# A change to a kernel

A Trainium2 kernel in Tile. Each change is traced through the code before it is run; then its result is given, and at the end why.

## The inputs

From the reference program:

~~~python
D_MODEL = 1024
BATCH = 1
SEQ = 256
DEPTH = 1
D_MIX = D_MODEL
LRU_WIDTH = D_MIX // 4
LRU_BLOCKS = 4
LRU_CONV = 4
LRU_C = 8.0
HG_HEADS = 4
HG_DK = 64
HG_DV = 64
HG_CHUNK = 64
ATT_HEADS = 8
ATT_HD = 64
MOBA_BLOCK = 256
MOBA_TOPK = 3
Q_BLOCK = 64
D_FF = 4 * D_MODEL
EPS = 1e-6
NEG = -1e30
TINY = 1e-30
SPLITS = (LRU_WIDTH, LRU_WIDTH,
          HG_HEADS * HG_DK, HG_HEADS * HG_DK, HG_HEADS * HG_DV, HG_HEADS * HG_DV,
          ATT_HEADS * ATT_HD, ATT_HEADS * ATT_HD, ATT_HEADS * ATT_HD)
D_IN = sum(SPLITS)
D_OUT_CAT = LRU_WIDTH + HG_HEADS * HG_DV + ATT_HEADS * ATT_HD
GLA_HEADS = 4
GLA_DK = 128
GLA_DV = 256
GLA_RANK = 16
GLA_TAU = 16.0
GLA_CHUNK = 64
GLA_QK = GLA_HEADS * GLA_DK
GLA_V = GLA_HEADS * GLA_DV
SGU_GROUPS = 8
SGU_CH = D_MODEL // SGU_GROUPS
SGU_W = SGU_GROUPS * SGU_CH
SGU_CHUNK = 128
PEER_HEADS = 8
PEER_NKEYS = 128
PEER_NEXP = PEER_NKEYS * PEER_NKEYS
PEER_DQ = 256
PEER_TOPK = 16
PEER_BLOCK = 128
IN_WIDTH = sum(IN_SIZES)
def setup_inputs(seed=0):
    out = dict(first_inputs(seed))
    for name, value in second_inputs(seed + 1).items():
        if name != "x":
            out[name + "_2"] = value
    return out
def setup_inputs(seed=0):
    import zlib
    import numpy as np
    out = dict(_drawn_inputs(seed))
    spreads = {}
    factors = {'lru_ba': 8.0,
     'lru_bx': 8.0,
     'hg_norm_w': 4.724,
     'lru_out_norm': 2.936,
     'b_ada_2': 4.011,
     'norm1_w_2': 8.0,
     'b_alpha_2': 8.0,
     'gla_norm_w_2': 8.0,
     'sgu_ln_w_2': 8.0,
     'sgu_ln_b_2': 8.0,
     'sgu_b_2': 8.0,
     'norm2_w_2': 8.0,
     'peer_w_q_2': 8.0,
     'peer_keys1_2': 8.0,
     'peer_keys2_2': 8.0,
     'peer_down_2': 8.0,
     'peer_up_2': 8.0,
     'final_norm_w_2': 2.818}
    for name, (base, spread) in spreads.items():
        noise = np.random.default_rng([zlib.crc32(name.encode()), seed]).standard_normal(out[name].shape)
        drawn = base * np.exp(spread * noise) if base else spread * noise
        out[name] = __import__('jax').numpy.asarray(drawn.astype(out[name].dtype))
    for name, factor in factors.items():
        out[name] = (out[name] * factor).astype(out[name].dtype)
    return out
~~~

## The kernel

This version passes the check below. Parts that the changes do not touch are left out, as marked.

~~~python
import math
from contextlib import ExitStack
import concourse.bass as bass
import concourse.tile as tile
from concourse import mybir
from concourse._compat import with_exitstack
F32 = mybir.dt.float32
F32R = mybir.dt.float32r
I32 = mybir.dt.int32
U32 = mybir.dt.uint32
AF = mybir.ActivationFunctionType
ALU = mybir.AluOpType
AX = mybir.AxisListType
PSUM = bass.MemoryType.PSUM
D = 1024
T = 256
P = 128
EPS = 1e-6
TINY = 1e-30
NPAIR = 64
NFIRST = 20
NSTORE = 44
# ... lines 23 to 31 left out
ROW = {"nf": 0, "glan": 1, "slw": 2, "slb": 3, "bg1": 4, "bg2": 5, "fn": 6}
@with_exitstack
def tile_kernel(ctx: ExitStack, tc: tile.TileContext, x, win, wout, ff1, ff2, wada, win2, walr, wout2, wq,
                down, up, gates, wau, sguw, keys, cols, rows, out):
    nc = tc.nc
    V, A, G, E, S = nc.vector, nc.scalar, nc.gpsimd, nc.tensor, nc.sync
    cp = ctx.enter_context(tc.tile_pool(name="cp", bufs=1))
    sp = ctx.enter_context(tc.tile_pool(name="sp", bufs=1))
    sm = ctx.enter_context(tc.tile_pool(name="sm", bufs=4))
# ... lines 41 to 43 left out
    def bank(name, tag="st"):
        return psm.tile([P, 512], F32, tag=tag, name=name)
    def work(name):
        return bank(name, "wk")
# ... lines 48 to 50 left out
    xpool = cx.enter_context(tc.tile_pool(name="xpool", bufs=1))
    xs = xpool.tile([P, 2, D], F32, name="xs")
    xr = x.rearrange("(a p) d -> p a d", p=P)
    for tt in range(2):
# ... lines 55 to 57 left out
    def col(name, i=0, n=1):
        o = COL[name][0] + i
        return colt[:, o:o + n]
    it = cp.tile([P, P], I32, name="it")
    G.iota(it, pattern=[[1, P]], base=0, channel_multiplier=0)
    isd = cp.tile([P, P], I32, name="isd")
    G.iota(isd, pattern=[[0, P]], base=0, channel_multiplier=1)
    xo = cp.tile([P, P], I32, name="xo")
    V.tensor_tensor(xo, it, isd, op=ALU.bitwise_xor)
    gt = cp.tile([P, P], F32, name="gt")
    V.tensor_tensor(gt, it, isd, op=ALU.is_gt)
    ident = cp.tile([P, P], F32, name="ident")
# ... lines 70 to 89 stand in the diff
            S.dma_start(raw, src)
        hi = sp.tile([P, 1024], F32R, name="whi", tag="whi", bufs=3)
# ... lines 92 to 97 stand in the diff
        hh, hl = h
        for k in range(8):
            E.matmul(po, wh[:, k], hh[:, k], start=(k == 0), stop=False)
            E.matmul(po, wh[:, k], hl[:, k], start=False, stop=False)
            E.matmul(po, wl[:, k], hh[:, k], start=False, stop=(k == 7))
    def mm_n(pos, w, h, k0, first, last):
        wh, wl = (a.rearrange("p (k n) -> p k n", k=2) for a in w)
        hh, hl = h
        for k in range(2):
            for tt in range(2):
                ts = slice(tt * P, (tt + 1) * P)
                f, l = first and k == 0, last and k == 1
                E.matmul(pos[tt], hh[:, k0 + k, ts], wh[:, k], start=f, stop=False)
                E.matmul(pos[tt], hh[:, k0 + k, ts], wl[:, k], start=False, stop=False)
                E.matmul(pos[tt], hl[:, k0 + k, ts], wh[:, k], start=False, stop=l)
    hhi = cp.tile([P, 8, T], F32R, name="hhi")
    hlo = cp.tile([P, 8, T], F32R, name="hlo")
    H = (hhi, hlo)
    def split(src, hi, lo, scale=None):
        if scale is None:
            A.activation(hi, src, AF.Copy)
            V.tensor_sub(lo, src, hi.bitcast(F32))
# ... lines 120 to 152 stand in the diff
                    split(pt[:, a], hhi[:, k], hlo[:, k], scale[:, k:k + 1])
                else:
                    tm = wp.tile([P, T], F32, name="tm", tag="tm", bufs=2)
                    V.tensor_scalar(tm, pt[:, a], scale[:, k:k + 1], shift[:, k:k + 1],
                                    op0=ALU.mult, op1=ALU.add)
                    split(tm, hhi[:, k], hlo[:, k])
    def last_n(px, srcs, ks, hs):
        ws = [tuple(a.rearrange("p (k n) -> p k n", k=2) for a in w) for w in srcs]
        hh, hl = hs
        for tt in range(2):
            ts = slice(tt * P, (tt + 1) * P)
            for n in range(2):
                wh, wl = ws[n]
                for k in range(2):
                    E.matmul(px[n][tt], hh[:, ks + k, ts], wh[:, k], start=False, stop=False)
                    E.matmul(px[n][tt], hh[:, ks + k, ts], wl[:, k], start=False, stop=False)
# ... lines 169 to 201 stand in the diff
        R = w1.tile([P, T], F32, name="R")
        A.activation(R, prr[:, 0:T], AF.Copy)
        RB = R[:, None, :].to_broadcast([P, 2, T])
# ... lines 205 to 211 left out
        bd = w1.tile([P, P], F32, name="bd")
        V.tensor_scalar(bd, xo, 64.0, None, op0=ALU.is_lt)
        rel = w1.tile([P, 3, P], F32, name="rel")
        for i, b in enumerate((0, P, 0)):
            G.iota(rel[:, i], pattern=[[-1, P]], base=b, channel_multiplier=1,
                   allow_small_or_imprecise_dtypes=True)
            if b == 0:
                G.affine_select(out=rel[:, i], in_=rel[:, i], pattern=[[-1, P]], compare_op=ALU.is_ge,
                                fill=3e32, base=0, channel_multiplier=1)
        cmask = w1.tile([P, 2 * T], F32, name="cmask")
        V.memset(cmask, 1.0)
        V.memset(cmask.rearrange("p (c i) -> p c i", i=64)[:, :, 0:1], 0.0)
# ... lines 224 to 230 stand in the diff
        lbr = w1.tile([P, 2], F32, name="lbr")
        V.reciprocal(lbr, lbe)
# ... lines 233 to 239 left out
        V.tensor_scalar(lbm, lbv, TINY, None, op0=ALU.max)
# ... lines 241 to 244 left out
        V.tensor_scalar(den, ab, 2.0, None, op0=ALU.add)
# ... lines 246 to 257 left out
        V.tensor_scalar(nl, col("lam", 0, 2), -1.0, 0.0, op0=ALU.mult, op1=ALU.max)
        m2sp = w1.tile([P, 2], F32, name="m2sp")
        V.scalar_tensor_tensor(m2sp, pl, 2.0, nl, op0=ALU.mult, op1=ALU.add)
# ... lines 261 to 269 stand in the diff
                mm_t(v[:, a], chunk(win[i + a]), H)
            return v
        zf = w1.tile([P, 2, T], F32, name="zf")
        V.tensor_tensor(zf, tpair(0, "pzf"), RB, op=ALU.mult)
        sf = w1.tile([P, 2, T], F32, name="sf")
# ... lines 275 to 280 stand in the diff
        A.activation(qs, zq, AF.Sigmoid)
        V.tensor_mul(qs, qs, zq)
# ... lines 283 to 292 left out
        qe = w1.tile([P, 2, T], F32, name="qe")
        G.tensor_tensor(qe, qs, eb, op=ALU.mult)
# ... lines 295 to 299 left out
        G.tensor_tensor(kd, kd, kT, op=ALU.mult)
# ... lines 301 to 341 left out
        G.tensor_scalar(gy, gy, 0.044715, 1.0, op0=ALU.mult, op1=ALU.add)
        G.tensor_tensor(gy, gy, yy, op=ALU.mult)
        A.activation(gy, gy, AF.Tanh, scale=math.sqrt(2.0 / math.pi))
        V.scalar_tensor_tensor(gy, gy, 1.0, yy, op0=ALU.add, op1=ALU.mult)
        th = w1.tile([P, 2, 2, T], F32, name="th")
        for w_ in range(2):
# ... lines 348 to 359 left out
        V.scalar_tensor_tensor(aa, t2, 1.0, rd, op0=ALU.add, op1=ALU.mult)
        V.memset(aa[:, 1, 0:1], 0.0)
        A.activation(t2, t2, AF.Sqrt, scale=-1.0)
# ... lines 363 to 369 left out
        V.scalar_tensor_tensor(hl_, hl_, 0.5, gy, op0=ALU.mult, op1=ALU.mult)
# ... lines 371 to 376 left out
        V.tensor_scalar(rl, pv[:, 0:T], 1.0 / T, EPS, op0=ALU.mult, op1=ALU.add)
        A.activation(rl, rl, AF.Sqrt)
        V.reciprocal(rl, rl)
        yhi = w1.tile([P, 8, T], F32R, name="yhi")
        ylo = w1.tile([P, 8, T], F32R, name="ylo")
# ... lines 382 to 389 stand in the diff
        for i in range(2):
            V.tensor_tensor(ka[:, 2 * i:2 * i + 2], tpair(16 + 2 * i, "zck"), RB, op=ALU.mult)
        asum = w1.tile([P, 2, 8], F32, name="asum")
        def att_s(h):
            e, hf = divmod(h, 2)
            r = slice(64 * hf, 64 * hf + 64)
            pc = bank("psc")[:, 0:384].rearrange("p (a l) -> p a l", a=3)
            E.matmul(pc[:, 0], qa[r, e, 0:P], ka[r, e, 0:P], start=True, stop=True)
            E.matmul(pc[:, 1:3], qa[r, e, P:T], ka[r, e, :], start=True, stop=True)
            sc = w1.tile([P, 3, P], F32, name="sc", tag="sc", bufs=3)
            V.scalar_tensor_tensor(sc, rel, -(2.0 ** -(h + 1)), pc, op0=ALU.mult, op1=ALU.add)
            mx = sm.tile([P, 2], F32, name="mx")
            V.tensor_reduce(mx[:, 0:1], sc[:, 0], axis=AX.X, op=ALU.max, negate=True)
# ... lines 403 to 408 stand in the diff
            pT = w1.tile([P, 3, P], F32, name="pT", tag="pT", bufs=8)
            if h % 2:
                V.tensor_copy(pT, pq)
            else:
                A.activation(pT, pq, AF.Copy)
            return pT
        def att_v(h, pT):
            hs = slice(h * 64, h * 64 + 64)
# ... lines 417 to 432 stand in the diff
        for tt in range(2):
            for e in range(2):
                E.transpose(pk[:, tt, e * P:e * P + P], kd[:, e, tt * P:tt * P + P], ident)
        V.tensor_copy(kdn, pk)
        po = work("po")
        pov = po.rearrange("p (a c) -> p a c", a=2)
        first = True
        for e in range(2):
            for tt in range(2):
                for hf in range(2):
                    h = 2 * e + hf
                    E.matmul(pov[:, tt, h * 64:h * 64 + 64], att[hf][:, 2 * e + tt], vb[:, tt, h * 64:h * 64 + 64],
# ... lines 445 to 468 stand in the diff
        V.tensor_reduce(ss8, o2, axis=AX.X, op=ALU.add)
        v8 = sm.tile([P, 8], F32, name="v8")
        V.tensor_scalar(v8, ss8, 1.0 / 64, EPS, op0=ALU.mult, op1=ALU.add)
        r8 = rsqrt(v8, 8)
# ... lines 473 to 475 left out
        pt = work("pyb").rearrange("p (a t) -> p a t", a=2)
        for e in range(2):
            for tt in range(2):
                E.transpose(pt[:, e, tt * P:tt * P + P], gb[:, tt, e * P:e * P + P], ident)
        split(pt, yhi[:, 2:4], ylo[:, 2:4], col("hgn"))
        pn = [acc("zcv0"), acc("zcv1")]
        for kp in range(4):
# ... lines 483 to 490 stand in the diff
        oa = w1.tile([P, 2, 512], F32, name="oa")
        for tt in range(2):
# ... lines 493 to 503 stand in the diff
            for a in range(2):
                j = 2 * i + a
                split(pt[:, a], yhi[:, 4 + j], ylo[:, 4 + j], col("aon", j))
        px = [[acc(f"px{n}{tt}") for tt in range(2)] for n in range(2)]
        for i, kp in enumerate((0, 1, 2)):
            for n in range(2):
                mm_n(px[n], chunk(wout[n, kp]), (yhi, ylo), 2 * kp, i == 0, False)
        last_n(px, [chunk(wout[n, 3]) for n in range(2)], 6, (yhi, ylo))
        for tt in range(2):
            for n in range(2):
                sl = xs[:, tt, n * 512:(n + 1) * 512]
                V.tensor_add(sl, sl, px[n][tt])
# ... lines 516 to 522 stand in the diff
    gate1 = row(w2, "bg1")
    gate2 = row(w2, "bg2")
    glan = row(w2, "glan")
    slw = row(w2, "slw")
    slb = row(w2, "slb")
    with ExitStack() as c1:
# ... lines 529 to 545 stand in the diff
                mm_t(po[:, a], chunk(ff1[2 * j + a]), H)
            u = wf.tile([P, 2, T], F32, name="u", tag="u", bufs=2)
            A.activation(u, po, AF.Relu)
# ... lines 549 to 553 left out
        def ff_b(j, u):
            if j == 15:
                last_n(px, [chunk(ff2[n, j]) for n in range(2)], 0, u)
                return
# ... lines 558 to 597 stand in the diff
    V.tensor_scalar(ge, xo, 64.0, None, op0=ALU.is_lt)
    cau = wn.tile([P, P], U32, name="cau")
    tge = wn.tile([P, P], F32, name="tge")
    V.tensor_tensor(tge, it, isd, op=ALU.is_ge)
    V.tensor_mul(cau, ge, tge)
    cm2 = wn.tile([P, D], F32, name="cm2")
    V.memset(cm2, 1.0)
# ... lines 605 to 611 stand in the diff
    S.dma_start(r3[:, :, 0:16], walr)
    plr = bank("plr")
    mm_t(plr[:, 0:T], chunk(None, raw), H)
    alr = wn.tile([16, T], F32, name="alr")
# ... lines 616 to 626 left out
    A.activation(nz, nz, AF.Ln, bias=1.0)
    V.scalar_tensor_tensor(zz, zz, 0.0, nz, op0=ALU.min, op1=ALU.subtract)
# ... lines 629 to 632 left out
    A.activation(eg, gc, AF.Exp, scale=1.0 / 16)
    en = nz
    A.activation(en, gc, AF.Exp, scale=-1.0 / 16)
# ... lines 636 to 639 left out
    A.activation(et, et, AF.Exp, scale=1.0 / 16)
# ... lines 641 to 653 left out
    def nat2(i, name):
        pn_ = [acc(name + "0"), acc(name + "1")]
        for kp in range(4):
            mm_n(pn_, chunk(win2[i + kp]), H, 2 * kp, kp == 0, kp == 3)
        return pn_
    vg = wn.tile([P, 2, D], F32, name="vg")
    for n in range(2):
        pn = nat2(8 + 4 * n, "zv")
        for tt in range(2):
            A.activation(vg[:, tt, n * 512:(n + 1) * 512], pn[tt], AF.Copy)
    ktn = wn.tile([P, 2, 512], F32, name="ktn")
    for tt in range(2):
# ... lines 666 to 671 left out
    for tt in range(2):
        pa = work("pga").rearrange("p (h t) -> p h t", h=4)
        ts = slice(tt * P, tt * P + P)
# ... lines 675 to 679 left out
    for c in range(3):
        tt, r = divmod(c, 2)
        rs = slice(64 * r, 64 * r + 64)
        for h in range(4):
            pd = bank("pgd")
            E.matmul(pd[:, 0:T], ktn[rs, tt, h * P:h * P + P], vg[rs, tt, h * T:h * T + T], start=True, stop=True)
            sn = wn.tile([P, T], F32, name="gs", tag=f"gs{c}{h}", bufs=1)
# ... lines 687 to 691 left out
    sv = wn.tile([P, 2, D], F32, name="sv")
    svs = sm.tile([P, 4], F32, name="svs")
    for n in range(2):
        pn = nat2(16 + 4 * n, "zsv")
        for tt in range(2):
            A.activation(sv[:, tt, n * 512:(n + 1) * 512], pn[tt], AF.Gelu, accum_out=svs[:, 2 * tt + n:2 * tt + n + 1])
    su = wn.tile([P, 2, D], F32, name="su")
    for n in range(2):
# ... lines 700 to 706 stand in the diff
    V.tensor_scalar(mu, mu, 1.0 / D, None, op0=ALU.mult)
    for tt in range(2):
# ... lines 709 to 749 stand in the diff
            o_ = og[h // 2][:, h % 2]
            vv = vg[:, tt, h * T:h * T + T]
            E.matmul(o_, aT[:, tt, h], vv, start=(h % 2 == 0), stop=False, skip_group_check=True)
            for r_ in range(2):
# ... lines 754 to 758 left out
        for h in range(4):
            junk = wn.tile([P, T], F32, name="jk", tag="jk", bufs=1)
            A.activation(junk, og[h // 2][:, h % 2], AF.Square, accum_out=s4[:, h:h + 1])
        V.tensor_scalar(s4, s4, 1.0 / T, EPS, op0=ALU.mult, op1=ALU.add)
# ... lines 763 to 782 stand in the diff
            V.tensor_tensor(rr[:, tt, sl], px[n][tt], gate1[:, sl], op=ALU.mult)
# ... lines 784 to 790 stand in the diff
    S.dma_start(xd, xs)
    S.dma_start(gd2, gate2[0:1, :])
# ... lines 793 to 800 left out
    G.iota(iof, pattern=[[1, P]], base=0, channel_multiplier=0, allow_small_or_imprecise_dtypes=True)
    def exp_a(j):
# ... lines 803 to 805 left out
        at_ = ap.tile([P, 2, T], F32, name="at_", tag="at", bufs=NSTORE)
        A.activation(at_, po_, AF.Gelu)
        return at_
    at = {}
# ... lines 810 to 816 stand in the diff
            for a in range(2):
                mm_t(po_[:, a], chunk(wq[2 * i + a]), H)
# ... lines 819 to 827 left out
        G.iota(iop, pattern=[[1, 50]], base=0, channel_multiplier=0, allow_small_or_imprecise_dtypes=True)
# ... lines 829 to 831 left out
        for tt in range(2):
            v16 = wt.tile([P, 16, 16], F32, name="v16", tag="v16", bufs=1)
            x16 = wt.tile([P, 16, 16], U32, name="x16", tag="x16", bufs=1)
            for hs in range(16):
                s_ = sco[tt][:, hs]
# ... lines 837 to 844 left out
            x4 = xf.rearrange("p (h s) k -> p h s k", s=2)
# ... lines 846 to 888 left out
            gg = wt.tile([P, 8, 16], F32, name="gg", tag="gg", bufs=1)
# ... lines 890 to 903 left out
    with ExitStack() as c3:
        wg = c3.enter_context(tc.tile_pool(name="wg", bufs=2))
        nxt = NFIRST
        ib = iof[:, None, :].to_broadcast([P, 4, P])
        for b in range(16):
            stg = wg.tile([P, P, 16], F32, name="stg")
            for q in range(4):
                t0 = b * 16 + q * 4
                sl = slice(t0, t0 + 4)
# ... lines 913 to 933 left out
    py = [[acc(f"py{n}{tt}") for tt in range(2)] for n in range(2)]
    with ExitStack() as c3:
# ... lines 936 to 938 left out
        def exp_b(j):
# ... lines 940 to 945 left out
            for a in range(2):
                V.tensor_tensor(pp[:, a].rearrange("p (b t) -> p b t", t=16),
                                at[j][:, a].rearrange("p (b t) -> p b t", t=16), grs[0][:, :, 2 * a8 + a], op=ALU.mult)
# ... lines 949 to 986 stand in the diff
    def pt(w):
        k, n = w.shape
        return w.reshape(8, P, n // P, P).transpose(2, 1, 0, 3).reshape(n // P, P, 1024)
    def pn(w):
# ... lines 991 to 1007 left out
    q, k, v, r, lr, su, sv, ga, gb = (w[:, o[i]:o[i + 1]] for i in range(9))
# ... lines 1009 to 1034 left out
def kernel(**inputs):
# ... lines 1036 to 1041 left out
    for name in _INS:
        v = packed[name]
        arrays[f"in_{name}_dram"] = v
        args.append(nc.dram_tensor(f"in_{name}_dram", v.shape, mybir.dt.from_np(v.dtype), kind="ExternalInput").ap())
    args.append(nc.dram_tensor("out_0_dram", (T, D), F32, kind="ExternalOutput").ap())
# ... lines 1047 to 1050 left out
~~~

## The check

Each version is built for the chip and then run in the instruction-level simulator with its race detector on. The run must end, and the outputs must be finite and agree with the reference within bounds. A version can fail by a data race, a semaphore race, a deadlock, NaN or inf, wrong values, a read of memory that it has not written, or a refusal by the build. The simulator fills memory that was never written with NaN and refuses most reads of bytes that still belong to an earlier tile. Tile gives a tile its slot at its first write; tiles of one tag take their slots in the order in which the code first writes them, while other ready work may be reordered; a deadlock over slots is found when the kernel is built.

## Change 1, to the kernel above

~~~diff
--- before.py
+++ after.py
@@ -70,20 +70,22 @@
     V.tensor_scalar(ident, xo, 0.0, None, op0=ALU.is_equal)
     ones = cp.tile([P, P], F32, name="ones")
     V.memset(ones, 1.0)
-    def rsqrt(v, n):
-        i = sm.tile([P, n], I32, name="rs_i", tag=f"rsi{n}")
+    def rsqrt(v, n, tag=""):
+        tag = f"{tag}{n}"
+        i = sm.tile([P, n], I32, name="rs_i", tag="rsi" + tag)
         V.tensor_scalar(i, v.bitcast(I32), 1, None, op0=ALU.logical_shift_right)
-        y = sm.tile([P, n], I32, name="rs_y", tag=f"rsy{n}")
+        y = sm.tile([P, n], I32, name="rs_y", tag="rsy" + tag)
         V.tensor_scalar(y, i, -1, 0x5F3759DF, op0=ALU.mult, op1=ALU.add)
         y = y.bitcast(F32)
         for _ in range(3):
-            a = sm.tile([P, n], F32, name="rs_a", tag=f"rsa{n}")
+            a = sm.tile([P, n], F32, name="rs_a", tag="rsa" + tag)
             V.tensor_mul(a, y, y)
             V.scalar_tensor_tensor(a, a, -0.5, v, op0=ALU.mult, op1=ALU.mult)
-            z = sm.tile([P, n], F32, name="rs_z", tag=f"rsz{n}")
+            z = sm.tile([P, n], F32, name="rs_z", tag="rsz" + tag)
             V.scalar_tensor_tensor(z, a, 1.5, y, op0=ALU.add, op1=ALU.mult)
             y = z
         return y
+    side = [None, 0]
     def chunk(src, raw=None):
         if raw is None:
             raw = sp.tile([P, 1024], F32, name="raw", tag="raw", bufs=4)
@@ -92,6 +94,9 @@
         A.activation(hi, raw, AF.Copy)
         lo = sp.tile([P, 1024], F32R, name="wlo", tag="wlo", bufs=3)
         V.tensor_sub(lo, raw, hi.bitcast(F32))
+        side[1] += 1
+        if side[0] is not None and side[1] % 2 == 0:
+            next(side[0], None)
         return hi, lo
     def mm_t(po, w, h, nk=8, fresh=True):
         wh, wl = (a.rearrange("p (k n) -> p k n", k=8) for a in w)
@@ -120,33 +125,32 @@
         else:
             A.activation(hi, src, AF.Identity, scale=scale)
             V.scalar_tensor_tensor(lo, src, scale, hi.bitcast(F32), op0=ALU.mult, op1=ALU.subtract)
-    def rstd_of(src, wp, n=D, both=False):
-        ss = sm.tile([P, 2], F32, name="ss")
-        for tt in range(2):
-            if both:
-                junk = wp.tile([P, n], F32, name="junk", tag=f"junk{tt}", bufs=1)
-            else:
-                junk = wp.tile([P, n], F32, name="junk", tag="junk", bufs=1)
-            if tt == 0 or not both:
-                A.activation(junk, src[:, tt], AF.Square, accum_out=ss[:, tt:tt + 1])
-            else:
-                V.scalar_tensor_tensor(junk, src[:, tt], 1.0, src[:, tt], op0=ALU.mult, op1=ALU.mult,
-                                       accum_out=ss[:, tt:tt + 1])
-        v = sm.tile([P, 2], F32, name="var")
-        V.tensor_scalar(v, ss, 1.0 / n, EPS, op0=ALU.mult, op1=ALU.add)
-        return rsqrt(v, 2)
+    def sumsq(eng, src, junk, out_):
+        if eng is A:
+            A.activation(junk, src, AF.Square, accum_out=out_)
+        else:
+            V.scalar_tensor_tensor(junk, src, 1.0, src, op0=ALU.mult, op1=ALU.mult, accum_out=out_)
+    def rstd_of(src, wp, n=D, engs=(A, A), tags=None):
+        r = []
+        for tt in range(2):
+            ss = sm.tile([P, 1], F32, name="ss")
+            junk = wp.tile([P, n], F32, name="junk", tag=tags[tt] if tags else f"junk{engs[tt] is A}", bufs=1)
+            sumsq(engs[tt], src[:, tt], junk, ss)
+            V.tensor_scalar(ss, ss, 1.0 / n, EPS, op0=ALU.mult, op1=ALU.add)
+            r.append(rsqrt(ss, 1, f"r{tt}"))
+        return r
     def norm_to_T(src, wp, scale, shift=None, r=None):
         xn = src
         if r is not None:
             xn = wp.tile([P, 2, D], F32, name="xn", tag="xn", bufs=1)
-            A.activation(xn[:, 0], src[:, 0], AF.Identity, scale=r[:, 0:1])
-            V.tensor_scalar(xn[:, 1], src[:, 1], r[:, 1:2], None, op0=ALU.mult)
+            A.activation(xn[:, 0], src[:, 0], AF.Identity, scale=r[0])
+            V.tensor_scalar(xn[:, 1], src[:, 1], r[1], None, op0=ALU.mult)
+        pts = [(bank if k2 % 2 else work)("ptr").rearrange("p (a t) -> p a t", a=2) for k2 in range(4)]
+        for tt in range(2):
+            for k in range(8):
+                E.transpose(pts[k // 2][:, k % 2, tt * P:(tt + 1) * P], xn[:, tt, k * P:(k + 1) * P], ident)
         for k2 in range(4):
-            pt = (bank if k2 % 2 else work)("ptr").rearrange("p (a t) -> p a t", a=2)
-            for a in range(2):
-                for tt in range(2):
-                    E.transpose(pt[:, a, tt * P:(tt + 1) * P],
-                                xn[:, tt, (2 * k2 + a) * P:(2 * k2 + a + 1) * P], ident)
+            pt = pts[k2]
             for a in range(2):
                 k = 2 * k2 + a
                 if shift is None:
@@ -169,33 +173,38 @@
                     E.matmul(px[n][tt], hl[:, ks + k, ts], wh[:, k], start=False, stop=(k == 1))
     modc = cp.tile([P, 48], F32, name="modc")
     silc = cp.tile([P, 8], F32, name="silc")
-    def ada(n, dst=None):
-        am = w2.tile([P, 512], F32, name="am", tag="am", bufs=2)
-        for kp in range(4):
-            raw = sp.tile([P, 1024], F32, name="rawa", tag="raw", bufs=4)
-            S.dma_start(raw, wada[n, kp])
-            for k in range(2):
-                w = raw[:, k * 512:(k + 1) * 512]
-                s = silc[:, 2 * kp + k:2 * kp + k + 1]
-                if kp + k == 0:
-                    V.tensor_scalar(am, w, s, None, op0=ALU.mult)
-                else:
-                    V.scalar_tensor_tensor(am, w, s, am, op0=ALU.mult, op1=ALU.add)
-        po = work("ada")
-        if dst is None:
-            for j in range(4):
-                E.matmul(po[:, j:j + 1], am[:, j * P:(j + 1) * P], ones[:, 0:1], start=True, stop=True)
-            V.tensor_add(modc[:, n * 4:n * 4 + 4], po[:, 0:4], col("bada", n * 4, 4))
-        else:
-            E.matmul(po, ones, am, start=True, stop=True)
-            V.tensor_add(dst, po, dst)
+    def ada_steps():
+        for n in range(12):
+            am = w2.tile([P, 512], F32, name="am", tag="am", bufs=2)
+            for kp in range(4):
+                raw = sp.tile([P, 1024], F32, name="rawa", tag="raw", bufs=4)
+                S.dma_start(raw, wada[n, kp])
+                for k in range(2):
+                    w = raw[:, k * 512:(k + 1) * 512]
+                    s = silc[:, 2 * kp + k:2 * kp + k + 1]
+                    if kp + k == 0:
+                        V.tensor_scalar(am, w, s, None, op0=ALU.mult)
+                    else:
+                        V.scalar_tensor_tensor(am, w, s, am, op0=ALU.mult, op1=ALU.add)
+                if kp < 3:
+                    yield
+            po = work("ada")
+            if n in (4, 5, 10, 11):
+                dst = (gate1 if n < 6 else gate2)[:, n % 2 * 512:n % 2 * 512 + 512]
+                E.matmul(po, ones, am, start=True, stop=True)
+                V.tensor_add(dst, po, dst)
+            else:
+                for j in range(4):
+                    E.matmul(po[:, j:j + 1], am[:, j * P:(j + 1) * P], ones[:, 0:1], start=True, stop=True)
+                V.tensor_add(modc[:, n * 4:n * 4 + 4], po[:, 0:4], col("bada", n * 4, 4))
+            yield
     with ExitStack() as c1:
         w1 = c1.enter_context(tc.tile_pool(name="w1", bufs=1))
         norm_to_T(xs, w1, col("norm_mix", 0, 8))
-        r1 = rstd_of(xs, w1)
+        r1 = rstd_of(xs, w1, engs=(V, V), tags=("qa", "ka"))
         dg = w1.tile([P, 2, P], F32, name="dg")
         for tt in range(2):
-            V.tensor_scalar(dg[:, tt], ident, r1[:, tt:tt + 1], None, op0=ALU.mult)
+            V.tensor_scalar(dg[:, tt], ident, r1[tt], None, op0=ALU.mult)
         prr = bank("prr")
         for tt in range(2):
             E.matmul(prr[:, tt * P:tt * P + P], ones, dg[:, tt], start=True, stop=True)
@@ -224,7 +233,7 @@
         gw = w1.tile([P, 4, P], F32, name="gw")
         G.memset(gw, 0.0)
         for b in range(2):
-            A.dma_start(gw[64 * b:64 * b + 64, :, 64 * b:64 * b + 64], gates[64 * b:64 * b + 64])
+            G.dma_start(gw[64 * b:64 * b + 64, :, 64 * b:64 * b + 64], gates[64 * b:64 * b + 64])
         lbe = w1.tile([P, 2], F32, name="lbe")
         V.tensor_sub(lbe, col("lb", 0, 2), col("lb", 0, 2))
         A.activation(lbe, lbe, AF.Exp)
@@ -261,9 +270,6 @@
         V.tensor_scalar(m2sp, m2sp, -2.0, None, op0=ALU.mult)
         hb = w1.tile([P, 4], F32, name="hb")
         V.tensor_scalar(hb, col("ba", 0, 4), 0.5, None, op0=ALU.mult)
-        sg = w1.tile([P, 8], F32, name="sg")
-        A.activation(sg, col("c", 0, 8), AF.Sigmoid)
-        V.tensor_mul(silc, sg, col("c", 0, 8))
         def tpair(i, name):
             v = acc(name).rearrange("p (a t) -> p a t", a=2)
             for a in range(2):
@@ -275,6 +281,9 @@
         A.activation(sf, zf, AF.Sigmoid)
         kT = w1.tile([P, 2, T], F32, name="kT")
         A.activation(kT, zf, AF.Sigmoid, scale=-1.0)
+        sg = w1.tile([P, 8], F32, name="sg")
+        tc.keep_in_program_order(A.activation(sg, col("c", 0, 8), AF.Sigmoid))
+        V.tensor_mul(silc, sg, col("c", 0, 8))
         zq = w1.tile([P, 2, T], F32, name="zq")
         V.tensor_tensor(zq, tpair(2, "pzq"), RB, op=ALU.mult)
         qs = zf
@@ -382,8 +391,8 @@
         for e in range(2):
             V.scalar_tensor_tensor(s3[:, e], hl_[:, e], col("lon", e), rl, op0=ALU.mult, op1=ALU.mult)
         split(s3, yhi[:, 0:2], ylo[:, 0:2])
-        qa = w1.tile([P, 4, T], F32, name="qa")
-        ka = w1.tile([P, 4, T], F32, name="ka")
+        qa = w1.tile([P, 4, T], F32, name="qa", tag="qa")
+        ka = w1.tile([P, 4, T], F32, name="ka", tag="ka")
         for i in range(2):
             V.scalar_tensor_tensor(qa[:, 2 * i:2 * i + 2], tpair(12 + 2 * i, "zcq"), 0.125, RB, op0=ALU.mult,
                                    op1=ALU.mult)
@@ -403,6 +412,8 @@
             V.tensor_reduce(mx[:, 1:2], sc[:, 1:3], axis=AX.XY, op=ALU.max, negate=True)
             A.activation(sc[:, 0], sc[:, 0], AF.Exp, bias=mx[:, 0:1], accum_out=asum[:, 0, h:h + 1])
             A.activation(sc[:, 1:3], sc[:, 1:3], AF.Exp, bias=mx[:, 1:2], accum_out=asum[:, 1, h:h + 1])
+            return sc
+        def att_t(h, sc):
             pq = bank("ppt")[:, 0:384].rearrange("p (a l) -> p a l", a=3)
             for i in range(3):
                 E.transpose(pq[:, i], sc[:, i], ident)
@@ -417,16 +428,20 @@
             E.matmul(pav[0][:, hs], pT[:, 0], va[:, 0, hs], start=True, stop=True)
             E.matmul(pav[1][:, hs], pT[:, 1], va[:, 0, hs], start=True, stop=False)
             E.matmul(pav[1][:, hs], pT[:, 2], va[:, 1, hs], start=False, stop=True)
-        pTs = [att_s(h) for h in range(8)]
+        scs, pTs = [att_s(0), att_s(1)], []
+        for h in range(8):
+            pTs.append(att_t(h, scs[h]))
+            if h < 6:
+                scs.append(att_s(h + 2))
         pn = [acc("zbi0"), acc("zbi1")]
         for kp in range(4):
             mm_n(pn, chunk(win[4 + kp]), H, 2 * kp, kp == 0, kp == 3)
         vb = w1.tile([P, 2, T], F32, name="vb")
         gb = w1.tile([P, 2, T], F32, name="gb")
         for tt in range(2):
-            A.activation(vb[:, tt], pn[tt][:, 0:T], AF.Identity, scale=r1[:, tt:tt + 1])
-            A.activation(gb[:, tt], pn[tt][:, T:2 * T], AF.Sigmoid, scale=r1[:, tt:tt + 1])
-            V.scalar_tensor_tensor(gb[:, tt], pn[tt][:, T:2 * T], r1[:, tt:tt + 1], gb[:, tt], op0=ALU.mult,
+            A.activation(vb[:, tt], pn[tt][:, 0:T], AF.Identity, scale=r1[tt])
+            A.activation(gb[:, tt], pn[tt][:, T:2 * T], AF.Sigmoid, scale=r1[tt])
+            V.scalar_tensor_tensor(gb[:, tt], pn[tt][:, T:2 * T], r1[tt], gb[:, tt], op0=ALU.mult,
                                    op1=ALU.mult)
         kdn = w1.tile([P, 2, T], F32, name="kdn")
         pk = work("pk").rearrange("p (a c) -> p a c", a=2)
@@ -445,24 +460,30 @@
                              start=first, stop=False, skip_group_check=True)
                     first = False
         eb4 = eb.rearrange("p a (c i) -> p a c i", i=64)
-        st = [None, None]
-        for c in range(4):
+        sn = []
+        for cs in ((0, 1), (2,)):
+            pd = work("pd")
+            for i, c in enumerate(cs):
+                rs = slice(64 * (c % 2), 64 * (c % 2) + 64)
+                for e in range(2):
+                    q = 2 * i + e
+                    E.matmul(pd[:, q * P:q * P + P], kdn[rs, c // 2, e * P:e * P + P], vb[rs, c // 2, e * P:e * P + P],
+                             start=True, stop=True)
+            m = 2 * len(cs)
+            s_ = w1.tile([P, m, P], F32, name=f"sn{cs[0]}")
+            V.tensor_tensor(s_, pd[:, 0:m * P].rearrange("p (q n) -> p q n", q=m),
+                            bd[:, None, :].to_broadcast([P, m, P]), op=ALU.mult)
+            sn += [s_[:, q] for q in range(m)]
+        for c in (1, 2):
+            for e in range(2):
+                V.scalar_tensor_tensor(sn[2 * c + e], sn[2 * c - 2 + e], eb4[:, e, c, 63:64], sn[2 * c + e],
+                                       op0=ALU.mult, op1=ALU.add)
+        for c in range(1, 4):
             tt, r = divmod(c, 2)
             rs = slice(64 * r, 64 * r + 64)
-            if c:
-                for e in range(2):
-                    E.matmul(pov[rs, tt, e * P:e * P + P], qe[:, e, c * 64:c * 64 + 64], st[e], start=False,
-                             stop=(c == 3 and e == 1), skip_group_check=True)
-            if c < 3:
-                for e in range(2):
-                    pd = work("pd")
-                    E.matmul(pd[:, 0:P], kdn[rs, tt, e * P:e * P + P], vb[rs, tt, e * P:e * P + P],
-                             start=True, stop=True)
-                    sn = w1.tile([P, P], F32, name="sn", tag=f"sn{e}", bufs=2)
-                    V.tensor_mul(sn, pd[:, 0:P], bd)
-                    if c:
-                        V.scalar_tensor_tensor(sn, st[e], eb4[:, e, c, 63:64], sn, op0=ALU.mult, op1=ALU.add)
-                    st[e] = sn
+            for e in range(2):
+                E.matmul(pov[rs, tt, e * P:e * P + P], qe[:, e, c * 64:c * 64 + 64], sn[2 * c - 2 + e], start=False,
+                         stop=(c == 3 and e == 1), skip_group_check=True)
         o2 = w1.tile([P, 8, 64], F32, name="o2")
         A.activation(o2, po.rearrange("p (h e) -> p h e", h=8), AF.Square)
         ss8 = sm.tile([P, 8], F32, name="ss8")
@@ -483,8 +504,8 @@
             mm_n(pn, chunk(win[20 + kp]), H, 2 * kp, kp == 0, kp == 3)
         va = w1.tile([P, 2, 512], F32, name="va")
         for tt in range(2):
-            A.activation(va[:, tt], pn[tt], AF.Identity, scale=r1[:, tt:tt + 1])
-        pav = [work("pav0"), work("pav1")]
+            A.activation(va[:, tt], pn[tt], AF.Identity, scale=r1[tt])
+        pav = [bank("pav0"), bank("pav1")]
         for h in range(8):
             att_v(h, pTs[h])
         V.reciprocal(asum, asum)
@@ -493,11 +514,11 @@
             V.tensor_tensor(oa[:, tt].rearrange("p (h e) -> p h e", h=8),
                             pav[tt].rearrange("p (h e) -> p h e", h=8),
                             asum[:, tt, :, None].to_broadcast([P, 8, 64]), op=ALU.mult)
-        r = rstd_of(oa, w1, 512)
-        for tt in range(2):
-            V.tensor_scalar(oa[:, tt], oa[:, tt], r[:, tt:tt + 1], None, op0=ALU.mult)
+        r = rstd_of(oa, w1, 512, (A, V), ("qa", "ka"))
+        for tt in range(2):
+            V.tensor_scalar(oa[:, tt], oa[:, tt], r[tt], None, op0=ALU.mult)
         for i in range(2):
-            pt = bank("pyc").rearrange("p (a t) -> p a t", a=2)
+            pt = work("pyc").rearrange("p (a t) -> p a t", a=2)
             for a in range(2):
                 for tt in range(2):
                     E.transpose(pt[:, a, tt * P:tt * P + P], oa[:, tt, (2 * i + a) * P:(2 * i + a + 1) * P], ident)
@@ -516,7 +537,7 @@
     def row(pool, name):
         r_ = pool.tile([P, D], F32, name=f"row_{name}")
         i = ROW[name]
-        A.dma_start(r_, rows[i:i + 1, :].to_broadcast([P, D]))
+        G.dma_start(r_, rows[i:i + 1, :].to_broadcast([P, D]))
         return r_
     c2 = ExitStack()
     w2 = c2.enter_context(tc.tile_pool(name="w2", bufs=1))
@@ -529,17 +550,11 @@
         wf = c1.enter_context(tc.tile_pool(name="wf", bufs=1))
         nf = row(wf, "nf")
         norm_to_T(xs, wf, col("norm_mlp", 0, 8))
-        rm = rstd_of(xs, wf)
-        rm2 = sm.tile([P, 2], F32, name="rm2", bufs=1)
-        V.tensor_mul(rm2, rm, rm)
+        rm2 = []
+        for tt, rm in enumerate(rstd_of(xs, wf)):
+            rm2.append(sm.tile([P, 1], F32, name=f"rm2{tt}", bufs=1))
+            V.tensor_mul(rm2[tt], rm, rm)
         px = [[acc(f"pf{n}{tt}") for tt in range(2)] for n in range(2)]
-        def ada_n(n):
-            g_ = None
-            if n in (4, 5):
-                g_ = gate1[:, (n - 4) * 512:(n - 3) * 512]
-            if n in (10, 11):
-                g_ = gate2[:, (n - 10) * 512:(n - 9) * 512]
-            ada(n, g_)
         def ff_a(j):
             po = bank("pff").rearrange("p (a t) -> p a t", a=2)
             for a in range(2):
@@ -558,40 +573,36 @@
             for n in range(2):
                 mm_n(px[n], chunk(ff2[n, j]), u, 0, j == 0, False)
         us = [ff_a(0)]
+        side[0] = ada_steps()
         for j in range(16):
             if j < 15:
                 us.append(ff_a(j + 1))
-            if j % 2 and j < 13:
-                ada_n(j // 2)
             ff_b(j, us[j])
-        ssa = sm.tile([P, 2], F32, name="ssa")
-        ssb = sm.tile([P, 2], F32, name="ssb")
+        rf, rfn = [], []
         for tt in range(2):
             for n in range(2):
                 sl = xs[:, tt, n * 512:(n + 1) * 512]
-                V.scalar_tensor_tensor(sl, px[n][tt], rm2[:, tt:tt + 1], sl, op0=ALU.mult, op1=ALU.add)
+                V.scalar_tensor_tensor(sl, px[n][tt], rm2[tt], sl, op0=ALU.mult, op1=ALU.add)
+            va = sm.tile([P, 1], F32, name="va")
+            vb_ = sm.tile([P, 1], F32, name="vb_")
             junk = wf.tile([P, D], F32, name="junk2", tag="junk2", bufs=2)
-            A.activation(junk, xs[:, tt], AF.Square, accum_out=ssa[:, tt:tt + 1])
+            A.activation(junk, xs[:, tt], AF.Square, accum_out=va)
             V.tensor_mul(xs[:, tt], xs[:, tt], nf)
             junk = wf.tile([P, D], F32, name="junk2", tag="junk2", bufs=2)
-            A.activation(junk, xs[:, tt], AF.Square, accum_out=ssb[:, tt:tt + 1])
-        V.tensor_scalar(ssa, ssa, 1.0 / D, EPS, op0=ALU.mult, op1=ALU.add)
-        rf = rsqrt(ssa, 2)
-        V.tensor_mul(ssb, ssb, rf)
-        V.tensor_mul(ssb, ssb, rf)
-        V.tensor_scalar(ssb, ssb, 1.0 / D, EPS, op0=ALU.mult, op1=ALU.add)
-        rn = rsqrt(ssb, 2)
-        rfn = sm.tile([P, 2], F32, name="rfn", bufs=1)
-        V.tensor_mul(rfn, rf, rn)
-        rf_ = sm.tile([P, 2], F32, name="rf_", bufs=1)
-        V.tensor_copy(rf_, rf)
+            A.activation(junk, xs[:, tt], AF.Square, accum_out=vb_)
+            V.tensor_scalar(va, va, 1.0 / D, EPS, op0=ALU.mult, op1=ALU.add)
+            ve = sm.tile([P, 1], F32, name="ve")
+            V.tensor_scalar(ve, va, EPS, None, op0=ALU.mult)
+            V.scalar_tensor_tensor(vb_, vb_, 1.0 / D, ve, op0=ALU.mult, op1=ALU.add)
+            rfn.append(rsqrt(vb_, 1, f"n{tt}"))
+            rf.append(rsqrt(va, 1, f"f{tt}"))
     sc1 = cp.tile([P, 8], F32, name="sc1")
     V.scalar_tensor_tensor(sc1, modc[:, 8:16], 1.0, col("n1", 0, 8), op0=ALU.add, op1=ALU.mult)
     wn = c2.enter_context(tc.tile_pool(name="wn", bufs=1))
     wau_t = wn.tile([16, 512], F32, name="wau_t")
-    A.dma_start(wau_t, wau)
+    G.dma_start(wau_t, wau)
     sguw_t = wn.tile([P, 8, P], F32, name="sguw_t")
-    A.dma_start(sguw_t, sguw)
+    G.dma_start(sguw_t, sguw)
     G.affine_select(out=sguw_t, in_=sguw_t, pattern=[[0, 8], [1, P]], compare_op=ALU.is_ge, fill=0.0, base=0,
                     channel_multiplier=-1)
     ge = wn.tile([P, P], F32, name="ge")
@@ -605,7 +616,7 @@
     V.memset(cm2.rearrange("p (c i) -> p c i", i=64)[:, :, 0:1], 0.0)
     norm_to_T(xs, wn, sc1, modc[:, 0:8], rfn)
     for tt in range(2):
-        A.activation(xs[:, tt], xs[:, tt], AF.Identity, scale=rf_[:, tt:tt + 1])
+        A.activation(xs[:, tt], xs[:, tt], AF.Identity, scale=rf[tt])
     raw = sp.tile([P, 1024], F32, name="rawl", tag="raw", bufs=4)
     r3 = raw.rearrange("p (k n) -> p k n", k=8)
     G.memset(raw, 0.0)
@@ -700,7 +711,6 @@
         pn = nat2(24 + 4 * n, "zsu")
         for tt in range(2):
             A.activation(su[:, tt, n * 512:(n + 1) * 512], pn[tt], AF.Gelu)
-        ada_n(6 + n)
     mu = sm.tile([P, 2], F32, name="mu")
     sv4 = svs.rearrange("p (a b) -> p a b", a=2)
     V.tensor_tensor(mu, sv4[:, :, 0], sv4[:, :, 1], op=ALU.add)
@@ -709,41 +719,9 @@
         V.tensor_scalar(sv[:, tt], sv[:, tt], mu[:, tt:tt + 1], None, op0=ALU.subtract)
     r = rstd_of(sv, wn)
     for tt in range(2):
-        V.scalar_tensor_tensor(sv[:, tt], sv[:, tt], r[:, tt:tt + 1], slw, op0=ALU.mult, op1=ALU.mult)
+        V.scalar_tensor_tensor(sv[:, tt], sv[:, tt], r[tt], slw, op0=ALU.mult, op1=ALU.mult)
         G.tensor_tensor(sv[:, tt], sv[:, tt], slb, op=ALU.add)
-    rr = wn.tile([P, 2, D], F32, name="rr")
-    for n in range(2):
-        sl = slice(n * 512, (n + 1) * 512)
-        pn = nat2(32 + 4 * n, "zr")
-        for tt in range(2):
-            A.activation(rr[:, tt, sl], pn[tt], AF.Sigmoid)
-            V.tensor_tensor(rr[:, tt, sl], rr[:, tt, sl], pn[tt], op=ALU.mult)
-            G.tensor_tensor(rr[:, tt, sl], rr[:, tt, sl], glan[:, sl], op=ALU.mult)
-        ada_n(8 + n)
-    tg = wn.tile([P, 2, 512], F32, name="tg")
-    for n in range(2):
-        sl = slice(n * 512, (n + 1) * 512)
-        pn = nat2(40 + 4 * n, "zga")
-        for tt in range(2):
-            A.activation(tg[:, tt], pn[tt], AF.Sigmoid)
-            G.tensor_tensor(rr[:, tt, sl], rr[:, tt, sl], tg[:, tt], op=ALU.mult)
-        ada_n(10 + n)
-    for n in range(2):
-        sl = slice(n * 512, (n + 1) * 512)
-        pn = nat2(48 + 4 * n, "zgb")
-        for tt in range(2):
-            A.activation(tg[:, tt], pn[tt], AF.Sigmoid)
-            G.tensor_tensor(su[:, tt, sl], su[:, tt, sl], tg[:, tt], op=ALU.mult)
-    for tt in range(2):
-        for g4 in range(2):
-            ps = bank("psg").rearrange("p (g c) -> p g c", g=4)
-            for g in range(4):
-                gg = g4 * 4 + g
-                E.matmul(ps[:, g], sguw_t[:, gg], sv[:, tt, gg * P:gg * P + P], start=True, stop=True)
-            for g in range(4):
-                gg = g4 * 4 + g
-                s_ = su[:, tt, gg * P:gg * P + P]
-                V.scalar_tensor_tensor(s_, ps[:, g], col("sgub", gg), s_, op0=ALU.add, op1=ALU.mult)
+    on = wn.tile([P, 2, D], F32, name="on", tag="xn", bufs=1)
     for tt in range(2):
         og = [f(f"og{i}").rearrange("p (h e) -> p h e", h=2) for i, f in enumerate((bank, work))]
         for h in range(4):
@@ -763,20 +741,53 @@
         r4 = rsqrt(s4, 4)
         for h in range(4):
             sl = slice(h * T, h * T + T)
-            V.scalar_tensor_tensor(rr[:, tt, sl], og[h // 2][:, h % 2], r4[:, h:h + 1], rr[:, tt, sl],
+            V.scalar_tensor_tensor(on[:, tt, sl], og[h // 2][:, h % 2], r4[:, h:h + 1], glan[:, sl],
                                    op0=ALU.mult, op1=ALU.mult)
-        V.tensor_add(rr[:, tt], rr[:, tt], su[:, tt])
-    for k2 in range(4):
-        pt = bank("pmt").rearrange("p (a t) -> p a t", a=2)
-        for a in range(2):
+    for tt in range(2):
+        for g4 in range(2):
+            ps = bank("psg").rearrange("p (g c) -> p g c", g=4)
+            for g in range(4):
+                gg = g4 * 4 + g
+                E.matmul(ps[:, g], sguw_t[:, gg], sv[:, tt, gg * P:gg * P + P], start=True, stop=True)
+            for g in range(4):
+                gg = g4 * 4 + g
+                s_ = su[:, tt, gg * P:gg * P + P]
+                V.scalar_tensor_tensor(s_, ps[:, g], col("sgub", gg), s_, op0=ALU.add, op1=ALU.mult)
+    rr = wn.tile([P, 2, D], F32, name="rr")
+    for n in range(2):
+        sl = slice(n * 512, (n + 1) * 512)
+        pn = nat2(32 + 4 * n, "zr")
+        for tt in range(2):
+            A.activation(rr[:, tt, sl], pn[tt], AF.Sigmoid)
+            V.tensor_tensor(rr[:, tt, sl], rr[:, tt, sl], pn[tt], op=ALU.mult)
+            G.tensor_tensor(rr[:, tt, sl], rr[:, tt, sl], on[:, tt, sl], op=ALU.mult)
+    tg = wn.tile([P, 2, 512], F32, name="tg")
+    for n in range(2):
+        sl = slice(n * 512, (n + 1) * 512)
+        pn = nat2(40 + 4 * n, "zga")
+        for tt in range(2):
+            A.activation(tg[:, tt], pn[tt], AF.Sigmoid)
+            G.tensor_tensor(rr[:, tt, sl], rr[:, tt, sl], tg[:, tt], op=ALU.mult)
+    mhi = wn.tile([P, 8, T], F32R, name="mhi", tag="sv")
+    mlo = wn.tile([P, 8, T], F32R, name="mlo", tag="vg")
+    for n in range(2):
+        sl = slice(n * 512, (n + 1) * 512)
+        pn = nat2(48 + 4 * n, "zgb")
+        for tt in range(2):
+            A.activation(tg[:, tt], pn[tt], AF.Sigmoid)
+            V.tensor_mul(tg[:, tt], su[:, tt, sl], tg[:, tt])
+            V.tensor_add(rr[:, tt, sl], rr[:, tt, sl], tg[:, tt])
+        for k2 in (2 * n, 2 * n + 1):
+            pt = bank("pmt").rearrange("p (a t) -> p a t", a=2)
             for tt in range(2):
-                E.transpose(pt[:, a, tt * P:tt * P + P], rr[:, tt, (2 * k2 + a) * P:(2 * k2 + a + 1) * P], ident)
-        split(pt, hhi[:, 2 * k2:2 * k2 + 2], hlo[:, 2 * k2:2 * k2 + 2])
+                for a in range(2):
+                    E.transpose(pt[:, a, tt * P:tt * P + P], rr[:, tt, (2 * k2 + a) * P:(2 * k2 + a + 1) * P], ident)
+            split(pt, mhi[:, 2 * k2:2 * k2 + 2], mlo[:, 2 * k2:2 * k2 + 2])
     px = [[acc(f"pw{n}{tt}") for tt in range(2)] for n in range(2)]
     for kp in range(3):
         for n in range(2):
-            mm_n(px[n], chunk(wout2[n, kp]), H, 2 * kp, kp == 0, False)
-    last_n(px, [chunk(wout2[n, 3]) for n in range(2)], 6, H)
+            mm_n(px[n], chunk(wout2[n, kp]), (mhi, mlo), 2 * kp, kp == 0, False)
+    last_n(px, [chunk(wout2[n, 3]) for n in range(2)], 6, (mhi, mlo))
     for tt in range(2):
         for n in range(2):
             sl = slice(n * 512, (n + 1) * 512)
@@ -784,7 +795,7 @@
             V.tensor_add(xs[:, tt, sl], xs[:, tt, sl], rr[:, tt, sl])
     sc2 = cp.tile([P, 8], F32, name="sc2")
     V.scalar_tensor_tensor(sc2, modc[:, 32:40], 1.0, col("n2", 0, 8), op0=ALU.add, op1=ALU.mult)
-    norm_to_T(xs, wn, sc2, modc[:, 24:32], rstd_of(xs, wn, both=True))
+    norm_to_T(xs, wn, sc2, modc[:, 24:32], rstd_of(xs, wn, engs=(A, V)))
     xd = dp.tile([P, 2, D], F32, name="xd")
     gd2 = dp.tile([1, D], F32, name="gd2")
     gd = dp.tile([16, P, P * 16], F32, name="gd")
@@ -810,7 +821,7 @@
     with ExitStack() as c3:
         wt = c3.enter_context(tc.tile_pool(name="wt", bufs=1))
         kt = wt.tile([P, 2, P], F32, name="kt")
-        A.dma_start(kt, keys)
+        G.dma_start(kt, keys)
         sco = [wt.tile([P, 16, P], F32, name=f"sco{tt}") for tt in range(2)]
         for i in range(8):
             po_ = acc("pqq").rearrange("p (a t) -> p a t", a=2)
@@ -949,38 +960,54 @@
             ph = wg.tile([P, 2, T], F32R, name="ph")
             pl_ = wg.tile([P, 2, T], F32R, name="pl_")
             split(pp, ph, pl_)
-            for a in range(2):
-                wh, wl = chunk(up[2 * j + a])
-                for tt in range(2):
-                    ts = slice(tt * P, tt * P + P)
-                    for (x_, w_) in ((ph, wh), (ph, wl), (pl_, wh)):
-                        for n in range(2):
-                            E.matmul(py[n][tt], x_[:, a, ts], w_[:, n * 512:(n + 1) * 512],
-                                     start=(j == 0 and a == 0 and x_ is ph and w_ is wh),
-                                     stop=(j == NPAIR - 1 and a == 1 and x_ is pl_))
+            ws = [chunk(up[2 * j + a]) for a in range(2)]
+            order = [(a, tt) for a in range(2) for tt in range(2)]
+            if j == NPAIR - 1:
+                order = [(a, tt) for tt in range(2) for a in range(2)]
+            for a, tt in order:
+                ts = slice(tt * P, tt * P + P)
+                wh, wl = ws[a]
+                for (x_, w_) in ((ph, wh), (ph, wl), (pl_, wh)):
+                    for n in range(2):
+                        E.matmul(py[n][tt], x_[:, a, ts], w_[:, n * 512:(n + 1) * 512],
+                                 start=(j == 0 and a == 0 and x_ is ph and w_ is wh),
+                                 stop=(j == NPAIR - 1 and a == 1 and x_ is pl_))
+        def half(name, src):
+            t_ = ap.tile([P, 512], F32, name=name, tag="at", bufs=NSTORE)
+            G.dma_start(t_, src)
+            return t_
         for j in range(NPAIR):
             if nxt < NPAIR:
                 at[nxt] = exp_a(nxt)
                 nxt += 1
+                if nxt == NPAIR:
+                    i = ROW["fn"]
+                    sl = [slice(0, 512), slice(512, 1024)]
+                    x4 = [[half(f"x4{tt}{n}", xd[:, tt, sl[n]]) for n in range(2)] for tt in range(2)]
+                    g2 = [half(f"g2{n}", gd2[0:1, sl[n]].to_broadcast([P, 512])) for n in range(2)]
+                    fn = [half(f"fn{n}", rows[i:i + 1, sl[n]].to_broadcast([P, 512])) for n in range(2)]
             exp_b(j)
-    with ExitStack() as c3:
-        we = c3.enter_context(tc.tile_pool(name="we", bufs=1))
-        fn = row(we, "fn")
-        xs = we.tile([P, 2, D], F32, name="xs5")
-        S.dma_start(xs, xd)
-        gate2 = we.tile([P, D], F32, name="gate2e")
-        A.dma_start(gate2, gd2[0:1, :].to_broadcast([P, D]))
-        yt = we.tile([P, 2, D], F32, name="yt")
-        for tt in range(2):
+        orr = out.rearrange("(a p) d -> p a d", p=P)
+        for tt in range(2):
+            ssq = sm.tile([P, 2], F32, name="ssq")
+            ws = []
             for n in range(2):
-                sl = slice(n * 512, (n + 1) * 512)
-                V.tensor_tensor(yt[:, tt, sl], py[n][tt], gate2[:, sl], op=ALU.mult)
-                V.tensor_add(xs[:, tt, sl], xs[:, tt, sl], yt[:, tt, sl])
-        r = rstd_of(xs, we, both=True)
-        orr = out.rearrange("(a p) d -> p a d", p=P)
-        for tt in range(2):
-            V.scalar_tensor_tensor(yt[:, tt], xs[:, tt], r[:, tt:tt + 1], fn, op0=ALU.mult, op1=ALU.mult)
-            S.dma_start(orr[:, tt], yt[:, tt])
+                w = ap.tile([P, 512], F32, name="w", tag="at", bufs=NSTORE)
+                V.tensor_tensor(w, py[n][tt], g2[n], op=ALU.mult)
+                V.tensor_add(x4[tt][n], x4[tt][n], w)
+                sumsq(A, x4[tt][n], w, ssq[:, n:n + 1])
+            for n in range(2):
+                w = ap.tile([P, 512], F32, name="w2", tag="at", bufs=NSTORE)
+                V.tensor_mul(w, x4[tt][n], fn[n])
+                ws.append(w)
+            ss = sm.tile([P, 1], F32, name="sse")
+            V.tensor_add(ss, ssq[:, 0:1], ssq[:, 1:2])
+            V.tensor_scalar(ss, ss, 1.0 / D, EPS, op0=ALU.mult, op1=ALU.add)
+            r = rsqrt(ss, 1, f"e{tt}")
+            A.activation(ws[0], ws[0], AF.Identity, scale=r)
+            S.dma_start(orr[:, tt, 0:512], ws[0])
+            V.tensor_scalar(ws[1], ws[1], r, None, op0=ALU.mult)
+            S.dma_start(orr[:, tt, 512:1024], ws[1])
 def _pack(inputs):
     import numpy as np
     g = {k: np.asarray(v) for k, v in inputs.items()}
~~~

### Trace

1. Hunks in order.
- `rsqrt`: per-call tags in `sm` (bufs 4).
- `chunk`: every second call advances the generator `side[0]`.
- `rstd_of`: per-`tt` [P,1] results, junk tags chosen by the caller. `norm_to_T`: four PSUM tiles (2 "wk", 2 "st") written tt-outer.
- `ada_steps`: generator; tags "am", "raw", "wk"; writes `modc`, `gate1`, `gate2`.
- `r1`: junk on tags "qa", "ka".
- DMAs of `gw`, rows, `wau_t`, `sguw_t`, `kt`: ACT queue to GpSimd queue.
- `silc` moved later; `qa`, `ka` tagged.
- `att_s`/`att_t` split; tags "sc" (bufs 3), "st".
- State `sn`: several matmuls per `pd` bank.
- `pav` to "st", `pyc` to "wk".
- FFN: `rm2`, `side[0]`, new `rf`/`rfn` algebra.
- GLA/SGU reorder: `on` on tag "xn", `mhi`/`mlo` on tags "sv"/"vg".
- `exp_b` order, `half` tiles on tag "at", new tail.

2. Generator pace. Each n yields 4 times (kp 0, 1, 2, then after the add): 48 advances, about 96 chunk calls. After `side[0]` is set, the FFN makes 15×2 + 16×2 = 62 calls, so 31 advances whatever the parity. Block n is finished on advance 4n+4: n=0..3 by advance 16, n=6 by 28. `sc1` reads `modc[:, 8:16]` (n=2,3) and `norm_to_T` reads `modc[:, 0:8]` (n=0,1), both traced after the FFN: written.
Afterwards: 1 call for `plr`, 8 for `vg`, 8 `sv`, 8 `su`, 24 for zr/zga/zgb: 49 printed calls against 34 needed. The last advance falls at the latest inside zga. `gate1` (n=4,5) is read and `modc[:, 24:40]` (n=6..9) is read after `wout2`; `gate2` is read by `S.dma_start(gd2, ...)` later still. All follow their writers. The generator is exhausted before `w2` closes, so `next(side[0], None)` is then inert.

3. Generator slots. Does `po = work("ada")` inside `chunk` meet two held "wk" tiles? Chunk calls in that span write into `bank("pff")`, `bank("plr")` and `acc` tiles. `ada` is written and read within a single advance, so it frees its slot. The calls in lines 641 to 653 are left out. "raw" tiles are each consumed in the advance that loads them. `am` has 2 slots and lives four advances. `silc` is written in the `w1` block, before the first advance.

4. `norm_to_T`. At tt=0, k=0..7 first-writes `pts[0..3]`; the splits come only after tt=1. Kept in the written order, this takes two slots each of "wk" and "st". The earlier `po` held one "wk" slot while its later matmuls waited for `st`, computed from `pd`, also on "wk", so "wk" has at least 2. PSUM has 8 banks; four `acc` tiles live together in `px`, leaving 4 for "st" and "wk", consistent with 2 and 2. The `psm` definition is left out. In the third call `px` ("pf") is already consumed; in the second, `px` is created afterwards. Transposes are fp32 and overwrite distinct columns, so the reorder changes no value.

5. Tags "qa"/"ka". Junk [P,1024] fp32 is 4 KiB, as is `qa` [P,4,256]. Junk passes `bufs=1`, the pool has bufs 1. Order on "qa": junk of `r1`, `qa`, junk for `oa`. The last reader of `qa` is `att_s(7)`, traced well before `rstd_of(oa, ...)`. `r1[tt]` sits on tag "rszr{tt}1": three z tiles per call, four slots. The second call (on `oa`) needs up to two live z tiles; the last read of `r1` is `A.activation(va[:, tt], ..., scale=r1[tt])`, before that call. No cycle.

6. Attention pipeline. "st" order: psc0, psc1, ppt0, psc2, ppt1, ... each is read once and freed. "sc": sc2 is written after `att_t(0)` has read sc0; at most 3 live at h=0 or 3; at h=6,7 none is added. `pav` takes both "st" slots after ppt7 is copied; `pyc` then uses "wk", where `po` and `pyb` are already consumed.

7. State matmuls. First trip, `cs = (0, 1)`, one tile `pd = work("pd")`, 512 fp32, one bank:
- i=0, c=0: `rs = 0:64`, q=0,1, columns 0:128, 128:256.
- i=1, c=1: `rs = 64:128`, q=2,3, columns 256:384, 384:512.
Operands are `kdn[rs, ...]` and `vb[rs, ...]`, K=64, output on all 128 partitions. The Trainium skill, "TensorE: Matmul & The Clock Gate", states that the row tile follows the operands' start partition and that matmuls in distinct row groups run concurrently. So q=0,1 use row tile 0 and q=2,3 use row tile 64.
Is anything between q=1 and q=2? They are neighbours on TensorE, writing disjoint columns of one tile; no read of `pd` comes until `V.tensor_tensor(s_, pd[:, 0:m * P]...)`. Tile gives two TensorE instructions queue order only. The Trainium skill, "PSUM — Partial Sum Buffer", states that different row tiles cannot access one bank at the same time, that software must synchronise them, and that such a pair raises the collision error. The removed block took a fresh `pd = work("pd")` for every matmul, so a bank passed from row tile 0 to 64 only through the VectorE read `V.tensor_mul(sn, pd[:, 0:P], bd)` and the slot release. That wait is gone: q=1 and q=2 write one bank and quadrant from different row tiles, unordered.
Second trip, `cs = (2,)`: `rs = 0:64` only, its own tile. The recurrence matches: sn[2+e] += sn[e]·eb(c=1), sn[4+e] += sn[2+e]·eb(c=2); chunk c reads sn[2c-2+e].

8. FFN algebra. Old: rf·rsqrt(ssb·rf²/D + EPS) = rsqrt(ssb/D + EPS·va), since rf² = 1/va. New `vb_ = vb_/D + ve` with `ve = va·EPS` is the same. Tags "n{tt}", "f{tt}" keep `rfn`, `rf` unshared.

9. GLA reorder. `on` takes "xn" after the first transposes read `xn`; it is last read in the zr loop, before the final `norm_to_T` takes the tag again. `mhi` waits for `sv` (last read by the "psg" matmuls), `mlo` for `vg` (last read by the `og` matmuls), both earlier; sizes are 8 KiB each. `H` stays intact for zgb n=1. Product: silu(r)·on·sigmoid(ga) + su'·sigmoid(gb), equal to the old form up to rounding.

10. Tail. `nxt` enters the j loop at a value set in lines left out; at `nxt == NPAIR` eight 2 KiB halves join tag "at" (44 slots). If about 44 are live, each half waits for an `exp_b` that frees one; as far as it is printed, `exp_b` does not depend on the halves (its lines 940 to 945 are left out). The last-trip order keeps `stop` on a=1 for each tt. GpSimd DMAs are plain fp32 copies; the final norm sums both halves over D.

11. Weighing. The row-tile pair in step 7 is in the printed code, present on every schedule, and met in the first layer. A slot deadlock (steps 4, 10) would come earlier, at build, but rests only on unseen lines. The forecast is a PSUM bank conflict on `pd`.

Verdict before the run: it fails with a data race (chance of passing: 22 in 100).

### Result

The version failed with a data race.

~~~text
PsumBankConflict: PSUM bank conflict (core 0): PE WRITE(pd_1228) and the earlier PE WRITE(pd_1228) both use PSUM bank 4, partitions 0-31, and nothing orders them: the earlier instruction is PE instruction #568 and engine PE is only synchronized with PE instructions through #556. PSUM collision: two Tensor Engine matmuls from different row tiles (stationary operands at SBUF partitions 0 and 64, tiling mode 64x128) write the same PSUM bank quadrant (partitions 0-127 and 0-127) without ordering. The PE array runs different row tiles of one tiling mode concurrently; on trn2 this is NRT error 1004 (PSUM_COLLISION) at 4 or more fp32 columns per matmul and silently wrong sums at 1-2 columns.
Prior Instruction I-1230 :  PE Matmult out=[dt.float32@pd_1228_set+128:[[512, 128], [1, 128]]] in=[dt.float32@vb_1204_set+128:[[512, 64], [1, 128]], dt.float32@kdn_1212_set+128:[[512, 64], [1, 128]]] start_tensor_calc=True stop_tensor_calc=True tile_size=(64, 128) tile_position=(0, 0) 
Current Instruction I-1231 :  PE Matmult out=[dt.float32@pd_1228_set+256:[[512, 128], [1, 128]]] in=[dt.float32@vb_1204_set+32768:[[512, 64], [1, 128]], dt.float32@kdn_1212_set+32768:[[512, 64], [1, 128]]] start_tensor_calc=True stop_tensor_calc=True tile_size=(64, 128) tile_position=(64, 0) 
~~~

## Trying a fix

Step 7 found this: I-1230 is q=1 (c=0, columns from 128, row tile 0), I-1231 is q=2 (c=1, columns from 256, row tile 64), both in `pd_1228`. Grouping chunks 0 and 2, whose `rs` is the same, gives each row tile its own tile and keeps the batching.

~~~diff
--- before.py
+++ after.py
@@ -461,6 +461,6 @@
                     first = False
         eb4 = eb.rearrange("p a (c i) -> p a c i", i=64)
-        sn = []
-        for cs in ((0, 1), (2,)):
+        sn = [None] * 6
+        for cs in ((0, 2), (1,)):
             pd = work("pd")
             for i, c in enumerate(cs):
@@ -474,5 +474,7 @@
             V.tensor_tensor(s_, pd[:, 0:m * P].rearrange("p (q n) -> p q n", q=m),
                             bd[:, None, :].to_broadcast([P, m, P]), op=ALU.mult)
-            sn += [s_[:, q] for q in range(m)]
+            for i, c in enumerate(cs):
+                for e in range(2):
+                    sn[2 * c + e] = s_[:, 2 * i + e]
         for c in (1, 2):
             for e in range(2):
~~~

Each `pd` now sees one row tile, and two live tiles never share a bank; reuse of a slot waits for the VectorE read. `sn` keeps its indexing by chunk, so the recurrence is unchanged, with the same two tiles of four and two blocks. The build already settled the slots, and tile counts stay. The remaining risk is a later fault in the reordered second layer or the tail, hidden because the run stopped early. Chance of passing: 80 in 100.

The patched version passed the check.

The run confirms the patch: the conflict on `pd` is gone and no later fault shows; the patched version was not run on a chip. It cures the fault, since each `pd` now takes matmuls of one row tile only. The four-and-two batching stays. What it gives up is order: chunk 1's state now comes from the second tile, so the recurrence's first step waits for both tiles.

## Why change 1 failed

The Trainium skill, "PSUM — Partial Sum Buffer", gives the rule: different row tiles may not access one PSUM bank at the same time, and software must order them. TensorE's queue order alone does not keep them apart. A chip would be harmed too: the pair raises the collision error, and these matmuls write 128 fp32 columns.

Before the change each matmul had a fresh `pd`, so a bank was reused only after `V.tensor_mul(sn, pd[:, 0:P], bd)` had read it.

The trace in hindsight. Step 7 decided it and holds. Steps 4 and 10 rested on left-out lines (the `psm` definition, the value of `nxt` on entering the j loop, lines 940 to 945), and step 3 left the chunk calls of an omitted block untraced. The failing version was built and ran as far as `pd`, so no slot deadlock stood in the way, and the patched version passes with those lines unchanged. That pass also supports the generator count of step 2 and the algebra of steps 8 and 9 for these inputs.

To carry over. When a change packs several matmuls into one PSUM tile, list each matmul's operand start partition; matmuls from different row tiles of one tiling mode that write the same bank and quadrant need separate tiles, or a wait or an explicit drain between them.
